# A change to a kernel

A Trainium2 kernel in Tile. Each change is traced through the code before it is run; then its result is given, and at the end why.

## The inputs

From the reference program:

~~~python
D_MODEL = 2048
BATCH = 1
SEQ = 512
DEPTH = 1
CHUNK = 64
EPS = 1e-6
MIX_WIDTH = D_MODEL
SSD_HEAD_DIM = 64
SSD_INNER = MIX_WIDTH // 2
SSD_HEADS = SSD_INNER // SSD_HEAD_DIM
SSD_GROUPS = 2
SSD_STATE = 128
SSD_CONV = 4
SSD_CONV_DIM = SSD_INNER + 2 * SSD_GROUPS * SSD_STATE
FOX_HEAD_DIM = 64
FOX_INNER = MIX_WIDTH - SSD_INNER
FOX_HEADS = FOX_INNER // FOX_HEAD_DIM
Q_BLOCK = 128
PEER_HEADS = 8
PEER_N_KEYS = 128
PEER_N_EXPERTS = PEER_N_KEYS * PEER_N_KEYS
PEER_KEY_DIM = 256
PEER_TOPK = 16
PEER_TOKEN_BLOCK = 128
IN_SPLITS = (SSD_INNER, SSD_CONV_DIM, SSD_HEADS, FOX_INNER, FOX_INNER, FOX_INNER, FOX_HEADS)
IN_PROJ_DIM = sum(IN_SPLITS)
kernel_name = "hymba_ssd_fox_peer_block"
_drawn_inputs = setup_inputs
def setup_inputs(seed: int = 0) -> dict:
    key = jax.random.key(seed)
    ks = jax.random.split(key, 20)
    f32 = jnp.float32
    nrm = lambda k, shape: jax.random.normal(k, shape, f32)
    dt0 = jnp.exp(jax.random.uniform(ks[5], (SSD_HEADS,), f32, np.log(1e-3), np.log(1e-1)))
    return {
        "x": nrm(ks[0], (BATCH, SEQ, D_MODEL)),
        "ln1_w": 1.0 + 0.02 * nrm(ks[1], (D_MODEL,)),
        "w_in": nrm(ks[2], (D_MODEL, IN_PROJ_DIM)) * D_MODEL ** -0.5,
        "conv_w": nrm(ks[3], (SSD_CONV, SSD_CONV_DIM)) * SSD_CONV ** -0.5,
        "conv_b": 0.02 * nrm(ks[4], (SSD_CONV_DIM,)),
        "dt_bias": dt0 + jnp.log(-jnp.expm1(-dt0)),
        "a_log": jnp.log(jax.random.uniform(ks[6], (SSD_HEADS,), f32, 1.0, 16.0)),
        "d_skip": 1.0 + 0.1 * nrm(ks[7], (SSD_HEADS,)),
        "ssd_norm_w": 1.0 + 0.02 * nrm(ks[8], (SSD_INNER,)),
        "fox_f_bias": jnp.linspace(1.0, 6.0, FOX_HEADS, dtype=f32) + 0.1 * nrm(ks[9], (FOX_HEADS,)),
        "w_out": nrm(ks[10], (MIX_WIDTH, D_MODEL)) * MIX_WIDTH ** -0.5,
        "ln2_w": 1.0 + 0.02 * nrm(ks[11], (D_MODEL,)),
        "peer_wq": nrm(ks[12], (D_MODEL, PEER_HEADS * PEER_KEY_DIM)) * D_MODEL ** -0.5,
        "peer_k1": nrm(ks[13], (PEER_HEADS, PEER_N_KEYS, PEER_KEY_DIM // 2)) * (PEER_KEY_DIM // 2) ** -0.5,
        "peer_k2": nrm(ks[14], (PEER_HEADS, PEER_N_KEYS, PEER_KEY_DIM // 2)) * (PEER_KEY_DIM // 2) ** -0.5,
        "peer_u": nrm(ks[15], (PEER_N_EXPERTS, D_MODEL)) * D_MODEL ** -0.5,
        "peer_v": nrm(ks[16], (PEER_N_EXPERTS, D_MODEL)) * PEER_HEADS ** -0.5,
        "lnf_w": 1.0 + 0.02 * nrm(ks[17], (D_MODEL,)),
    }
def setup_inputs(seed=0):
    import zlib
    import numpy as np
    out = dict(_drawn_inputs(seed))
    spreads = {}
    factors = {'ssd_norm_w': 8.366, 'lnf_w': 22.492, 'ln2_w': 14.494}
    for name, (base, spread) in spreads.items():
        noise = np.random.default_rng([zlib.crc32(name.encode()), seed]).standard_normal(out[name].shape)
        drawn = base * np.exp(spread * noise) if base else spread * noise
        out[name] = __import__('jax').numpy.asarray(drawn.astype(out[name].dtype))
    for name, factor in factors.items():
        out[name] = (out[name] * factor).astype(out[name].dtype)
    return out
~~~

## The kernel

This version passes the check below. Parts that the changes do not touch are left out, as marked.

~~~python
from contextlib import ExitStack
import numpy as np
import concourse.bass as bass
import concourse.tile as tile
from concourse import mybir
from concourse.masks import make_identity
F32 = mybir.dt.float32
F32R = mybir.dt.float32r
BF16 = mybir.dt.bfloat16
U32 = mybir.dt.uint32
AF = mybir.ActivationFunctionType
OP = mybir.AluOpType
AX = mybir.AxisListType
PSUM = bass.MemoryType.PSUM
DRAM = bass.MemoryType.DRAM
P = 128
T = 512
NT = 4
D = 2048
KC = 16
EPS = 1e-6
H = 16
HD = 64
PH = 8
TOPK = 16
NE = 16384
DT = 3
DN = DT * P
GB = 4
TG = 32
NTG = DN // TG
NEG = -3.0e38
LATE = 11
G_FIRST = 0.6
G_LAST = 0.6
LAG = 1
SIDE0 = -20.0
SIDE = 1.6
CAND = [16, 8, 5, 4, 3, 2, 2, 2] + [1] * 8
COFF = [int(s) for s in np.cumsum([0] + CAND)]
NCAND = COFF[-1]
B_DTF, B_SSD, B_QK, NWT = 0, 1, 13, 29
def bcast(ap, offset, dims):
    return bass.AP(tensor=ap.tensor, offset=ap.offset + offset, ap=[[0, P]] + dims)
class K:
    def __init__(self, tc, io, out, stop=None, dbg=None):
        self.tc, self.nc, self.io, self.out = tc, tc.nc, io, out
        self.stop, self.dbg = stop, dbg or {}
    def pool(self, es, name, bufs=1, space=None, **kw):
        if space is not None:
            kw["space"] = space
        if space is not DRAM:
            kw["reuse_waits"] = "tile"
        return es.enter_context(self.tc.tile_pool(name=name, bufs=bufs, **kw))
    def wload(self, src, shape, eng):
        nc = self.nc
        br, bh, bl = self.w_bufs
        raw = self.wp.tile(shape, F32, name="w_raw", tag="w_raw", bufs=br)
        nc.sync.dma_start(raw, src)
        hi = self.wp.tile(shape, F32R, name="w_hi", tag="w_hi", bufs=bh)
        lo = self.wp.tile(shape, F32R, name="w_lo", tag="w_lo", bufs=bl)
        nc.scalar.activation(hi, raw, AF.Copy)
        sub = eng.tensor_sub(lo, raw, hi.bitcast(F32))
        if eng is nc.gpsimd:
            self.pace = sub.ins
        else:
            self.pace_v = sub.ins
        return hi, lo
    def wpieces(self, src, n, piece, engines=None):
        nk, w = piece
        for i, k0 in enumerate(range(0, n, nk)):
            eng = engines[i % len(engines)] if engines else self.nc.vector
            hi, lo = self.wload(src[:, k0:k0 + nk, :], [P, nk, w], eng)
            for k in range(nk):
                yield k0 + k, hi[:, k, :], lo[:, k, :]
    def project_t(self, src, Th, Tl, ps=None):
        nc = self.nc
        if ps is None:
            ps = self.pp.tile([P, T], F32, name="mm", tag="mm", bufs=4)
        for kc, wh, wl in self.wpieces(src, KC, (8, P)):
            nc.tensor.matmul(ps, wh, Th[:, kc, :], start=(kc == 0), stop=False)
            nc.tensor.matmul(ps, wh, Tl[:, kc, :], start=False, stop=False)
            nc.tensor.matmul(ps, wl, Th[:, kc, :], start=False, stop=(kc == KC - 1))
        return ps
    def project_n(self, src, Th, Tl):
        nc = self.nc
        ps = [self.pp.tile([P, 512], F32, name="mm", tag="mm", bufs=4) for _ in range(NT)]
        for kc, wh, wl in self.wpieces(src, KC, (2, 512)):
            for t in range(NT):
                s = slice(t * P, (t + 1) * P)
                nc.tensor.matmul(ps[t], Th[:, kc, s], wh, start=(kc == 0), stop=False)
                nc.tensor.matmul(ps[t], Th[:, kc, s], wl, start=False, stop=False)
                nc.tensor.matmul(ps[t], Tl[:, kc, s], wh, start=False, stop=(kc == KC - 1))
        return ps
    def rstd(self, pool, ss, n, w, tag):
        nc = self.nc
        v = pool.tile([P, w], F32, name="rs_v", tag=tag + "v", bufs=2)
        r = pool.tile([P, w], F32, name="rs_r", tag=tag + "r", bufs=2)
        q = pool.tile([P, w], F32, name="rs_q", tag=tag + "q", bufs=2)
        nc.vector.tensor_scalar(v, ss, 1.0 / n, EPS, op0=OP.mult, op1=OP.add)
        nc.gpsimd.tensor_tensor(r, v, self.mhalf[:, :w], op=OP.pow)
        nc.vector.tensor_mul(q, r, r)
        nc.vector.tensor_mul(q, q, v)
        nc.vector.tensor_scalar(q, q, -0.5, 1.5, op0=OP.mult, op1=OP.add)
        nc.vector.tensor_mul(r, r, q)
        return r
    def to_T(self, src, t, Th, Tl, k0=0, n=KC):
        nc = self.nc
        for b in range(0, n, 4):
            tp = self.pp.tile([P, 4, P], F32, name="tp", tag="tp", bufs=2)
            for j in range(4):
                nc.tensor.transpose(tp[:, j, :], src[:, (b + j) * P:(b + j + 1) * P], self.ident)
            hs = Th[:, k0 + b:k0 + b + 4, t * P:(t + 1) * P]
            nc.scalar.activation(hs, tp, AF.Copy)
            nc.vector.tensor_sub(Tl[:, k0 + b:k0 + b + 4, t * P:(t + 1) * P], tp, hs.bitcast(F32))
    def lnrow(self, w):
        r = self.bp.tile([P, D], F32, name="lnrow", tag="lnrow", bufs=1)
        self.nc.sync.dma_start(r, bcast(w, 0, [[1, D]]))
        return r
    def new_T(self):
        return (self.tpool.tile([P, KC, T], F32R, name="T_hi", tag="T_hi", bufs=1),
                self.tpool.tile([P, KC, T], F32R, name="T_lo", tag="T_lo", bufs=1))
    def build(self):
        tc, nc = self.tc, self.nc
        with ExitStack() as es:
# ... lines 126 to 129 left out
            with ExitStack() as es_mid:
                with ExitStack() as es2:
# ... lines 132 to 134 left out
                    with ExitStack() as es3:
                        self.bp = self.pool(es3, "big")
                        self.front()
                        if self.stop == "front":
                            return
                        self.mid_split()
                    self.mid_out(es_mid)
                self.t2 = self.pool(es, "t2")
                self.sx = self.pool(es, "sx")
                self.mid_norm()
            self.wp = self.pool(es, "wpool2")
# ... lines 146 to 152 left out
    def dump(self, name, tile_ap):
        if name in self.dbg:
            self.nc.sync.dma_start(self.dbg[name], tile_ap)
    def consts(self):
        nc, io, cp = self.nc, self.io, self.cp
        self.ident = cp.tile([P, P], F32, name="ident")
        make_identity(nc, self.ident)
        self.identb = cp.tile([P, P], BF16, name="identb")
        nc.vector.tensor_copy(self.identb, self.ident)
        self.maskb = cp.tile([P, P], BF16, name="maskb")
# ... lines 163 to 165 left out
        self.maskT = cp.tile([P, P], F32, name="maskT")
# ... lines 167 to 169 left out
        self.iota = cp.tile([P, P], F32, name="iota")
        nc.gpsimd.iota(self.iota, pattern=[[1, P]], base=0, channel_multiplier=0,
                       allow_small_or_imprecise_dtypes=True)
        self.mhalf = cp.tile([P, 4], F32, name="mhalf")
        nc.vector.memset(self.mhalf, -0.5)
        self.convw = cp.tile([P, 12, 4], F32, name="convw")
        nc.scalar.dma_start(self.convw, io["conv_w"])
        self.convb = cp.tile([P, 12], F32, name="convb")
        nc.scalar.dma_start(self.convb, io["conv_b"])
        self.bias = cp.tile([64, 1], F32, name="bias")
# ... lines 180 to 182 left out
        self.sgn = cp.tile([64, 1], F32, name="sgn")
        nc.vector.memset(self.sgn[0:32, :], 1.0)
        nc.vector.memset(self.sgn[32:64, :], -1.0)
        self.alog = cp.tile([16, 1], F32, name="alog")
        nc.scalar.dma_start(self.alog, io["a_log"])
        self.dskip = cp.tile([P, H], F32, name="dskip")
        nc.scalar.dma_start(self.dskip, bcast(io["d_skip"], 0, [[1, H]]))
    def front(self):
        tc, nc, io = self.tc, self.nc, self.io
        Th, Tl = self.new_T()
        self.mixn = self.bp.tile([P, NT, 1024], F32, name="mixn", tag="mixn")
        self.mixf = self.bp.tile([P, 8, T], F32, name="mixf", tag="mixf")
        ln1 = self.lnrow(io["ln1_w"])
        with ExitStack() as es:
            xp = self.pool(es, "xp")
            for t in range(NT):
                xt = xp.tile([P, D], F32, name="xt", tag="xt", bufs=2)
                nc.sync.dma_start(xt, io["x"][t])
                jk = xp.tile([P, D], BF16, name="jk", tag="jk", bufs=2)
                ss = xp.tile([P, 1], F32, name="ss", tag="ss", bufs=2)
                nc.scalar.activation(jk, xt, AF.Square, accum_out=ss)
                r = self.rstd(xp, ss, D, 1, "n1")
                nc.vector.scalar_tensor_tensor(xt, xt, r, ln1, op0=OP.mult, op1=OP.mult)
                self.to_T(xt, t, Th, Tl)
            self.dtf(Th, Tl, xp)
        with ExitStack() as es:
            sp = self.pool(es, "ssd")
            for g in range(2):
                self.ssd(g, Th, Tl, sp)
        self.fox_v(Th, Tl)
        with ExitStack() as es:
            fp = self.pool(es, "fox")
            for hp in range(8):
                self.fox(hp, Th, Tl, fp)
        self.dump("mixn", self.mixn)
        self.dump("mixf", self.mixf)
    def dtf(self, Th, Tl, xp):
        nc, io, cp = self.nc, self.io, self.cp
        ps = self.project_t(io["wT"][B_DTF], Th, Tl)
        N = 64
        new = lambda n: xp.tile([N, T], F32, name=n, tag=n)
        v, e, s, s2, p = new("dv"), new("de"), new("dsx"), new("ds2"), new("dp")
        nc.vector.tensor_scalar(v, ps[:N, :], self.bias, self.sgn, op0=OP.add, op1=OP.mult)
        nc.vector.scalar_tensor_tensor(e, v, -1.0, v, op0=OP.mult, op1=OP.max)
        nc.scalar.activation(e, e, AF.Exp, scale=-1.0)
        nc.vector.tensor_scalar(s, e, 2.0, None, op0=OP.add)
        nc.vector.reciprocal(s, s)
        nc.vector.tensor_mul(s, s, e)
        nc.vector.tensor_mul(s2, s, s)
        nc.vector.tensor_scalar(p, s2, 1.0 / 19, None, op0=OP.mult)
        for c in (17, 15, 13, 11, 9, 7, 5, 3):
            nc.vector.scalar_tensor_tensor(p, p, 1.0 / c, s2, op0=OP.add, op1=OP.mult)
        nc.vector.scalar_tensor_tensor(p, p, 1.0, s, op0=OP.add, op1=OP.mult)
        nc.vector.tensor_scalar(p, p, 2.0, None, op0=OP.mult)
        sp = xp.tile([N, T], F32, name="softp")
        nc.vector.scalar_tensor_tensor(sp, v, 0.0, p, op0=OP.max, op1=OP.add)
        ab = xp.tile([N, T], F32, name="ab")
        nc.vector.memset(ab, 0.0)
        A = xp.tile([16, 1], F32, name="Aneg")
        nc.scalar.activation(A, self.alog, AF.Exp)
        nc.vector.tensor_scalar(e[0:16, :], sp[0:16, :], A, -1.0, op0=OP.mult, op1=OP.mult)
        ones = xp.tile([N, T], F32, name="ones", tag="ones")
        nc.vector.memset(ones, 1.0)
        for c in range(NT):
            s_ = slice(c * P, (c + 1) * P)
            nc.vector.tensor_tensor_scan(ab[0:16, s_], ones[0:16, s_], e[0:16, s_], 0.0,
                                         op0=OP.mult, op1=OP.add)
        nc.vector.tensor_tensor_scan(ab[32:48, :], ones[32:48, :], sp[32:48, :], 0.0,
                                     op0=OP.mult, op1=OP.subtract)
        self.rows = self.dp.tile([N, T], F32, name="rows")
        nc.scalar.dma_start(self.rows, ab)
        self.nab = cp.tile([P, NT, N], F32, name="nab")
        self.nsp = cp.tile([P, NT, N], F32, name="nsp")
        for src, dst in ((ab, self.nab), (sp, self.nsp)):
            tp = self.pp.tile([P, NT, N], F32, name="tp", tag="tp", bufs=2)
            for c in range(NT):
                nc.tensor.transpose(tp[:, c, :], src[:, c * P:(c + 1) * P], self.ident[:N, :N])
            nc.vector.tensor_copy(dst, tp)
        self.eac = cp.tile([P, NT, H], F32, name="eac")
        nc.scalar.activation(self.eac, self.nab[:, :, 0:16], AF.Exp)
        self.dump("ab", ab)
        self.dump("sp", sp)
    def conv(self, blk, ps, pool, tag):
        nc = self.nc
        acc = pool.tile([P, T], F32, name="cv_" + tag, tag="cv_" + tag, bufs=2 if tag == "x" else 1)
        w = lambda k: self.convw[:, blk, k:k + 1]
        nc.vector.tensor_scalar(acc, ps, w(3), self.convb[:, blk:blk + 1], op0=OP.mult, op1=OP.add)
        for k in range(3):
            n = 3 - k
            nc.vector.scalar_tensor_tensor(acc[:, n:], ps[:, :T - n], w(k), acc[:, n:],
                                           op0=OP.mult, op1=OP.add)
        nc.scalar.activation(acc, acc, AF.Silu)
        return acc
    def ssd(self, g, Th, Tl, sp):
        nc, io = self.nc, self.io
        wT = io["wT"]
        b0 = B_SSD + 6 * g
        R = 8
        CT = self.conv(10 + g, self.project_t(wT[b0 + 1], Th, Tl), sp, "C")
        BT = self.conv(8 + g, self.project_t(wT[b0], Th, Tl), sp, "B")
        Bn = sp.tile([P, NT, P], F32, name="Bn", tag="Bn")
        tp = self.pp.tile([P, NT, P], F32, name="tp", tag="tp", bufs=2)
# ... lines 285 to 287 left out
        xs = sp.tile([P, NT, 512], F32, name="xs", tag="xs")
        for j in range(4):
            xT = self.conv(4 * g + j, self.project_t(wT[b0 + 2 + j], Th, Tl), sp, "x")
            tp = self.pp.tile([P, NT, P], F32, name="tp", tag="tp", bufs=2)
# ... lines 292 to 298 left out
        nw = sp.tile([P, 512], F32, name="nw", tag="nw")
        nc.sync.dma_start(nw, bcast(io["ssd_norm_w"], g * 512, [[1, 512]]))
        ss = sp.tile([P, NT], F32, name="sss", tag="sss")
# ... lines 302 to 304 left out
        for c in range(NT):
            arow = sp.tile([P, R, P], F32, name="arow", tag="arow", bufs=1)
# ... lines 307 to 309 left out
            cd = sp.tile([P, R], F32, name="cd", tag="cd", bufs=2)
            dc = sp.tile([P, R], F32, name="dc", tag="dc", bufs=2)
# ... lines 312 to 317 left out
            cb = self.pp.tile([P, P], F32, name="at", tag="at", bufs=2)
            cs = slice(c * P, (c + 1) * P)
            nc.tensor.matmul(cb, BT[:, cs], CT[:, cs], start=True, stop=True)
            cbm = sp.tile([P, P], F32, name="cbm", tag="cbm", bufs=2)
            nc.vector.tensor_mul(cbm, cb, self.maskT)
            M = sp.tile([P, R, P], F32, name="M", tag="M", bufs=1)
            nc.vector.tensor_mul(M, arow, cbm[:, None, :].to_broadcast([P, R, P]))
            xdt = sp.tile([P, 512], F32, name="xdt", tag="xdt", bufs=1)
            nc.vector.tensor_mul(hv(xdt), hv(xs[:, c, :]), hb(dtn))
            yd = self.pp.tile([P, 512], F32, name="at", tag="at", bufs=2)
# ... lines 328 to 330 left out
            y = sp.tile([P, 512], F32, name="y", tag="y", bufs=2)
            nc.vector.tensor_mul(hv(y), hv(xs[:, c, :]), hb(self.dskip[:, g * R:(g + 1) * R]))
            nc.vector.tensor_add(y, y, yd)
            if c:
                yo = self.pp.tile([P, 512], F32, name="at", tag="at", bufs=2)
                nc.tensor.matmul(yo, CT[:, cs], prev, start=True, stop=True)
                tmp = sp.tile([P, 512], F32, name="yt", tag="yt", bufs=1)
                nc.vector.tensor_mul(hv(tmp), hv(yo), hb(self.eac[:, c, g * R:(g + 1) * R]))
                nc.vector.tensor_add(y, y, tmp)
            if c < NT - 1:
                nc.vector.tensor_mul(hv(xdt), hv(xdt), hb(dc))
                st = self.pp.tile([P, 512], F32, name="at", tag="at", bufs=2)
                nc.tensor.matmul(st, Bn[:, c, :], xdt, start=True, stop=True)
                new = sp.tile([P, 512], F32, name="prev", tag="prev", bufs=2)
# ... lines 345 to 356 left out
    def fox_v(self, Th, Tl):
        nc = self.nc
        self.vn = self.bp.tile([P, NT, 1024], F32, name="vn", tag="vn")
        for i in range(2):
            ps = self.project_n(self.io["wN"][2 + i], Th, Tl)
            for t in range(NT):
                nc.scalar.activation(self.vn[:, t, i * 512:(i + 1) * 512], ps[t], AF.Copy)
    def fox(self, hp, Th, Tl, fp):
        nc, io = self.nc, self.io
        q = fp.tile([P, T], F32, name="fq", tag="fq", bufs=2)
        k = fp.tile([P, T], F32, name="fk", tag="fk", bufs=2)
        nc.scalar.activation(q, self.project_t(io["wT"][B_QK + 2 * hp], Th, Tl), AF.Copy, scale=HD ** -0.5)
        nc.scalar.activation(k, self.project_t(io["wT"][B_QK + 2 * hp + 1], Th, Tl), AF.Copy)
        yT = self.pp.tile([P, T], F32, name="mm", tag="mm", bufs=4)
        for hh in range(2):
            h = 2 * hp + hh
            rs = slice(hh * HD, (hh + 1) * HD)
            crow = fp.tile([P, T], F32, name="crow", tag="crow", bufs=2)
            nc.sync.dma_start(crow, bcast(self.rows, (32 + h) * T, [[1, T]]))
            pT = fp.tile([P, NT, T], F32, name="pT", tag="pT", bufs=2)
            for t in range(NT):
                qe = (t + 1) * P
                S = self.pp.tile([P, T], F32, name="at", tag="at", bufs=2)
                ts_ = slice(t * P, qe)
                nc.tensor.matmul(S[:, :qe], q[rs, ts_], k[rs, :qe], start=True, stop=False,
                                 skip_group_check=True)
                nc.tensor.matmul(S[:, ts_], self.identb, self.maskb, start=False, stop=True,
                                 skip_group_check=True)
                pr = fp.tile([P, T], F32, name="pr", tag="pr", bufs=3)
                nc.vector.scalar_tensor_tensor(pr[:, :qe], S[:, :qe], self.nab[:, t, 32 + h:33 + h],
                                               crow[:, :qe], op0=OP.add, op1=OP.subtract)
                mx = fp.tile([P, 1], F32, name="mx", tag="mx", bufs=4)
                nc.vector.tensor_reduce(mx, pr[:, :qe], axis=AX.X, op=OP.max, negate=True)
                sm = fp.tile([P, 1], F32, name="sm", tag="sm", bufs=4)
                nc.scalar.activation(pr[:, :qe], pr[:, :qe], AF.Exp, bias=mx, accum_out=sm)
                nc.vector.reciprocal(sm, sm)
                nc.vector.tensor_scalar(pr[:, :qe], pr[:, :qe], sm, None, op0=OP.mult)
                tp = self.pp.tile([P, NT, P], F32, name="tp", tag="tp", bufs=2)
                for c in range(t + 1):
                    nc.tensor.transpose(tp[:, c, :], pr[:, c * P:(c + 1) * P], self.ident)
                nc.scalar.activation(pT[:, :t + 1, ts_], tp[:, :t + 1, :], AF.Copy)
                for c in range(t + 1):
                    nc.tensor.matmul(yT[rs, ts_], self.vn[:, c, h * HD:(h + 1) * HD], pT[:, c, ts_],
                                     start=(c == 0), stop=(c == t), skip_group_check=True)
        nc.vector.tensor_copy(self.mixf[:, hp, :], yT)
    def mid_split(self):
        nc = self.nc
        self.mixT = Th, Tl = self.new_T()
        for t in range(NT):
            self.to_T(self.mixn[:, t, :], t, Th, Tl, 0, 8)
        for c in range(8):
            nc.scalar.activation(Th[:, 8 + c, :], self.mixf[:, c, :], AF.Copy)
            nc.vector.tensor_sub(Tl[:, 8 + c, :], self.mixf[:, c, :], Th[:, 8 + c, :].bitcast(F32))
    def mid_out(self, es):
        nc, io = self.nc, self.io
        mp = self.mp = self.pool(es, "mid", side="right")
        self.ln2 = mp.tile([P, D], F32, name="ln2")
        nc.sync.dma_start(self.ln2, bcast(io["ln2_w"], 0, [[1, D]]))
        self.x1d = [self.dp.tile([P, D], F32, name=f"x1d{t}") for t in range(NT)]
        self.x1 = x1 = [mp.tile([P, D], F32, name=f"x1_{t}") for t in range(NT)]
        self.ss2 = ss = [mp.tile([P, 4], F32, name=f"ss2_{t}") for t in range(NT)]
        for dc in range(4):
            cs = slice(dc * 512, (dc + 1) * 512)
            for t in range(NT):
                nc.sync.dma_start(x1[t][:, cs], io["x"][t][:, cs])
            ps = self.project_n(io["wo"][dc], *self.mixT)
            for t in range(NT):
                nc.vector.tensor_add(x1[t][:, cs], x1[t][:, cs], ps[t])
                nc.scalar.dma_start(self.x1d[t][:, cs], x1[t][:, cs])
                jk = mp.tile([P, 512], BF16, name="jk2", tag="jk2", bufs=2)
                nc.scalar.activation(jk, x1[t][:, cs], AF.Square, accum_out=ss[t][:, dc:dc + 1])
    def mid_norm(self):
        nc, mp, x1 = self.nc, self.mp, self.x1
        self.T2 = [self.t2.tile([P, KC, DN], F32R, name=f"T2{n}") for n in "hl"]
        self.T3 = [self.sx.tile([P, KC, P], F32R, name=f"T3{n}", tag="row", bufs=2) for n in "hl"]
        self.h2n = self.sx.tile([P, D], F32, name="h2n")
        for t in range(NT):
            sm = mp.tile([P, 1], F32, name="sm2", tag="sm2", bufs=2)
            nc.vector.reduce_sum(sm, self.ss2[t], axis=AX.X)
            r = self.rstd(mp, sm, D, 1, "n2")
            o = self.h2n if t == DT else x1[t]
            nc.vector.scalar_tensor_tensor(o, x1[t], r, self.ln2, op0=OP.mult, op1=OP.mult)
            if t < DT:
                self.to_T(o, t, *self.T2)
            else:
                self.to_T(o, 0, *self.T3)
    def scores(self, tk):
        nc, io = self.nc, self.io
        kT = self.sx.tile([P, 16, P], F32, name="kT", tag="S", bufs=4)
        nc.sync.dma_start(kT, io["kT"])
        v = [tk.tile([P, PH, 2, TOPK], F32, name=f"tk_v{t}") for t in range(NT)]
        iu = [tk.tile([P, PH, 2, TOPK], U32, name=f"tk_iu{t}") for t in range(NT)]
        for c4 in range(4):
            qp = [self.pp.tile([P, DN], F32, name="mm", tag="mm", bufs=4) for _ in range(4)]
            q3 = self.pp.tile([P, 512], F32, name="at", tag="at", bufs=2)
            for kc, wh, wl in self.wpieces(io["wq"][c4], KC, (2, 512), (nc.vector, nc.gpsimd)):
                f, l = kc == 0, kc == KC - 1
                for j in range(4):
                    c = slice(j * P, (j + 1) * P)
                    nc.tensor.matmul(qp[j], wh[:, c], self.T2[0][:, kc, :], start=f, stop=False)
                    nc.tensor.matmul(qp[j], wh[:, c], self.T2[1][:, kc, :], start=False, stop=False)
                    nc.tensor.matmul(qp[j], wl[:, c], self.T2[0][:, kc, :], start=False, stop=l)
                nc.tensor.matmul(q3, self.T3[0][:, kc, :], wh, start=f, stop=False)
                nc.tensor.matmul(q3, self.T3[0][:, kc, :], wl, start=False, stop=False)
                nc.tensor.matmul(q3, self.T3[1][:, kc, :], wh, start=False, stop=l)
            qn = tk.tile([P, 512], F32, name="qn", tag="tk_oh", bufs=5)
            nc.scalar.activation(qn, q3, AF.Copy)
            tp = self.pp.tile([P, 4, P], F32, name="tp", tag="tp", bufs=2)
            for j in range(4):
                nc.tensor.transpose(tp[:, j, :], qn[:, j * P:(j + 1) * P], self.ident)
            for j in range(4):
                hh = c4 * 4 + j
                q = tk.tile([P, T], F32, name="pq", tag="tk_oh", bufs=5)
                nc.scalar.activation(q[:, :DN], qp[j], AF.Copy)
                nc.scalar.activation(q[:, DN:], tp[:, j, :], AF.Copy)
                sp = self.pp.tile([P, NT, P], F32, name="at", tag="at", bufs=2)
                for t in range(NT):
                    nc.tensor.matmul(sp[:, t, :], q[:, t * P:(t + 1) * P], kT[:, hh, :], start=True, stop=True)
                S = tk.tile([P, NT, P], F32, name="S", tag="tk_oh", bufs=5)
                nc.scalar.activation(S, sp, AF.Copy)
                for t in (3, 0, 1, 2):
                    self.top16(tk, S[:, t, :], v[t][:, hh // 2, hh % 2, :], iu[t][:, hh // 2, hh % 2, :], "mr1")
        return v, iu
    def top16(self, pool, S, v, i, tag):
        nc = self.nc
        w = S.shape[-1]
        s2 = pool.tile([P, w], F32, name="mr", tag=tag, bufs=2)
        nc.vector.max(out=v[:, 0:8], in_=S)
        nc.vector.max_index(out=i[:, 0:8], in_max=v[:, 0:8], in_values=S)
        nc.vector.match_replace(out=s2, in_to_replace=v[:, 0:8], in_values=S, imm_value=NEG)
        nc.vector.max(out=v[:, 8:16], in_=s2)
        nc.vector.max_index(out=i[:, 8:16], in_max=v[:, 8:16], in_values=s2)
    def topk(self, t, up, v, iu, res):
        nc = self.nc
        new = lambda n, shape, dt=F32, b=1: up.tile(shape, dt, name=n, tag=n, bufs=b)
# ... lines 492 to 496 left out
        for src, dst in ((v, cand), (ix, code)):
# ... lines 498 to 523 left out
        sm = new("tk_sm", [P, PH])
        nc.vector.reduce_sum(sm, g, axis=AX.X)
# ... lines 526 to 533 left out
    def gates(self, t, up, res):
        nc = self.nc
        new = lambda n, shape, dt=F32, b=1: up.tile(shape, dt, name=n, tag=n, bufs=b)
# ... lines 537 to 542 left out
        def turn():
            tp = self.pp.tile([P, 3, P], F32, name="tp", tag="tp", bufs=2)
            for j, src in enumerate((fi[:, 0, :], fi[:, 1, :], res["g"])):
                nc.tensor.transpose(tp[:, j, :], src, self.ident)
            nc.scalar.activation(tr, tp, AF.Copy)
        yield 1.0, turn
        yield None, None
        for p in range(P // TG):
            gb = [self.sx.tile([P, 64, TG], F32, name="gb", tag="S", bufs=4) for _ in range(2)]
            for k4 in range(0, TG, 4):
                A = up.tile([P, 4, P], F32, name="ga_A", tag="tk_oh", bufs=5)
                B = up.tile([P, 4, P], F32, name="ga_B", tag="tk_oh", bufs=5)
# ... lines 555 to 560 left out
                def mm(A=A, B=B, k4=k4, gb=gb, p=p):
                    tag = "at" if k4 % 8 else "tp"
                    ps = self.pp.tile([P, 4, P], F32, name=tag, tag=tag, bufs=2)
                    for k in range(4):
                        nc.tensor.matmul(ps[:, k, :], B[:, k, :], A[:, k, :], start=True, stop=True)
                    for i in range(2):
                        nc.scalar.activation(gb[i][:, :, k4:k4 + 4],
                                             ps[:, :, i * 64:(i + 1) * 64].rearrange("p k n -> p n k"), AF.Copy)
                    if k4 + 4 == TG:
                        for i in range(2):
                            nc.scalar.dma_start(self.Gd[:, t * (P // TG) + p, i * 64:(i + 1) * 64, :], gb[i])
                yield 1.6, mm
    def gather(self):
        nc, io = self.nc, self.io
        act = self.cp.tile([P, P], F32, name="act")
        def rows(src, j):
            row = self.sx.tile([P, D], F32, name="row", tag="row", bufs=2)
            with self.tc.issue_after(self.pace):
                nc.gpsimd.indirect_dma_start(out=row, out_offset=None, in_=src,
                                             in_offset=bass.IndirectOffsetOnAxis(ap=self.idx3[:, j:j + 1], axis=0))
            return row
        def dot(row, j):
            nc.vector.scalar_tensor_tensor(row, row, 1.0, self.h2n, op0=OP.mult, op1=OP.mult,
                                           accum_out=act[:, j:j + 1])
        def add(row, j):
            nc.vector.scalar_tensor_tensor(self.x2[DT], row, act[:, j:j + 1], self.x2[DT],
                                           op0=OP.mult, op1=OP.add)
        for src, use in ((io["u"], dot), (io["v"], add)):
# ... lines 589 to 599 left out
    def peer_init(self):
        self.NG = P // GB
        self.Gd = self.dp.tile([P, NTG, P, TG], F32, name="Gd")
        self.Ad = {}
        self.idx3 = self.cp.tile([P, P], U32, name="idx3")
        self.g3 = self.cp.tile([P, P], F32, name="g3")
        self.ga = None
        self.left = 2 * P
        self.todo = LATE * GB * (G_FIRST + G_LAST) + (self.NG - LATE) * GB * 2
        self.owed = 0.0
    def tick(self, share=1.0):
        self.todo -= share
        if self.ga is None:
            return
        self.owed += share * self.left / max(self.todo - 2, 1)
        while self.owed >= 1 and self.left:
            self.owed -= 1
            self.left -= 1
            next(self.ga, None)
    def up(self, gi, engines, side=None):
        nc = self.nc
        Th, Tl = self.T2
        A = self.sx.tile([P, GB, DN], F32, name="A", tag="A", bufs=2)
        for i in range(GB):
            ps = self.pp.tile([P, DN], F32, name="at", tag="at", bufs=2) if side is None else \
                self.pp.tile([P, DN], F32, name="mm", tag="mm", bufs=4)
# ... lines 626 to 634 left out
    def peer_prologue(self, tk, top):
# ... lines 636 to 657 left out
        m, state, later = main(), {"due": SIDE0, "on": True}, []
        def side():
            for w in later[:]:
                w[0] -= 1
# ... lines 662 to 674 left out
        with self.tc.manual_schedule(engines={nc.tensor.engine}):
            while state["on"]:
                A = self.up(gi, (nc.gpsimd,), side)
                self.Ad[gi] = self.dp.tile([P, GB, DN], F32, name=f"Ad{gi}")
# ... lines 679 to 681 left out
    def down(self, gi, A, fu, share=1.0):
        nc, io = self.nc, self.io
        G = fu.tile([P, NTG, GB, TG], F32, name="G", tag="G", bufs=1)
# ... lines 685 to 687 left out
        Wh = fu.tile([P, GB, DN], F32R, name="Wh", tag="Wh", bufs=2)
        Wl = fu.tile([P, GB, DN], F32R, name="Wl", tag="Wl", bufs=2)
        nc.scalar.activation(Wh, A, AF.Copy)
        nc.vector.tensor_sub(Wl, A, Wh.bitcast(F32))
        rows = io["v"][gi * GB * P:(gi + 1) * GB * P, :].rearrange("(b p) d -> p b d", p=P)
        for dc in range(4):
# ... lines 694 to 696 left out
            for t in range(DT):
                ps = self.pp.tile([P, 512], F32, name="mm", tag="mm", bufs=4)
# ... lines 699 to 706 left out
    def peer(self, es, first):
        nc, io = self.nc, self.io
        fu = self.pool(es, "fu")
        self.x2 = [self.sx.tile([P, D], F32, name="x2", tag="S", bufs=4) for _ in range(NT)]
        for t in range(NT):
            nc.scalar.dma_start(self.x2[t], self.x1d[t])
        before = None
        for gi in range(first, self.NG):
            A = self.up(gi, (nc.vector, nc.gpsimd))
# ... lines 716 to 718 left out
        for gi in range(first):
            A = self.sx.tile([P, GB, DN], F32, name="A", tag="A", bufs=2)
# ... lines 721 to 726 left out
        lnf = self.sx.tile([P, D], F32, name="lnf", tag="row", bufs=2)
        nc.scalar.dma_start(lnf, bcast(io["lnf_w"], 0, [[1, D]]))
        for t in (DT,) + tuple(range(DT)):
            x2 = self.x2[t]
            sm = fu.tile([P, 1], F32, name="sm3", tag="sm3", bufs=2)
            jk = self.sx.tile([P, D], BF16, name="jk3", tag="row", bufs=2)
# ... lines 733 to 736 left out
def build(tc, io, out, stop=None, dbg=None):
    K(tc, io, out, stop, dbg).build()
def layout(a):
# ... lines 740 to 750 left out
    t3 = lambda m: m.reshape(KC, P, -1).transpose(1, 0, 2)
# ... lines 752 to 755 left out
    out["wo"] = np.stack([t3(f["w_out"][:, i * 512:(i + 1) * 512]) for i in range(4)])
# ... lines 757 to 770 left out
def kernel(**inputs):
# ... lines 772 to 774 left out
    arrays, io = {}, {}
    for name, a in layout(inputs).items():
        arrays[f"in_{name}_dram"] = a
        io[name] = nc.dram_tensor(f"in_{name}_dram", a.shape, mybir.dt.from_np(a.dtype),
                                  kind="ExternalInput").ap()
    out = nc.dram_tensor("out_0_dram", (NT, P, D), F32, kind="ExternalOutput").ap()
# ... lines 781 to 785 left out
~~~

## The check

Each version is built for the chip and then run in the instruction-level simulator with its race detector on. The run must end, and the outputs must be finite and agree with the reference within bounds. A version can fail by a data race, a semaphore race, a deadlock, NaN or inf, wrong values, a read of memory that it has not written, or a refusal by the build. The simulator fills memory that was never written with NaN and refuses most reads of bytes that still belong to an earlier tile. Tile gives a tile its slot at its first write; tiles of one tag take their slots in the order in which the code first writes them, while other ready work may be reordered; a deadlock over slots is found when the kernel is built.

## Change 1, to the kernel above

~~~diff
--- before.py
+++ after.py
@@ -73,16 +73,17 @@
             hi, lo = self.wload(src[:, k0:k0 + nk, :], [P, nk, w], eng)
             for k in range(nk):
                 yield k0 + k, hi[:, k, :], lo[:, k, :]
-    def project_t(self, src, Th, Tl, ps=None):
-        nc = self.nc
-        if ps is None:
-            ps = self.pp.tile([P, T], F32, name="mm", tag="mm", bufs=4)
+    def project_t(self, src, Th, Tl, slot=None):
+        nc = self.nc
+        ps = self.pp.tile([P, T], F32, name="mm", tag="mm", bufs=4)
         for kc, wh, wl in self.wpieces(src, KC, (8, P)):
             nc.tensor.matmul(ps, wh, Th[:, kc, :], start=(kc == 0), stop=False)
             nc.tensor.matmul(ps, wh, Tl[:, kc, :], start=False, stop=False)
             nc.tensor.matmul(ps, wl, Th[:, kc, :], start=False, stop=(kc == KC - 1))
+            if slot and kc % 4 == 3:
+                slot()
         return ps
-    def project_n(self, src, Th, Tl):
+    def project_n(self, src, Th, Tl, slot=None):
         nc = self.nc
         ps = [self.pp.tile([P, 512], F32, name="mm", tag="mm", bufs=4) for _ in range(NT)]
         for kc, wh, wl in self.wpieces(src, KC, (2, 512)):
@@ -91,6 +92,8 @@
                 nc.tensor.matmul(ps[t], Th[:, kc, s], wh, start=(kc == 0), stop=False)
                 nc.tensor.matmul(ps[t], Th[:, kc, s], wl, start=False, stop=False)
                 nc.tensor.matmul(ps[t], Tl[:, kc, s], wh, start=False, stop=(kc == KC - 1))
+            if slot:
+                slot(kc)
         return ps
     def rstd(self, pool, ss, n, w, tag):
         nc = self.nc
@@ -134,12 +137,10 @@
                     self.tpool = self.pool(es2, "tpool")
                     with ExitStack() as es3:
                         self.bp = self.pool(es3, "big")
-                        self.front()
-                        if self.stop == "front":
-                            return
-                        self.mid_split()
-                    self.mid_out(es_mid)
-                self.t2 = self.pool(es, "t2")
+                        with ExitStack() as es_fox:
+                            self.front(es_fox)
+                            first = self.mid_first()
+                    self.mid(es_mid, es, first)
                 self.sx = self.pool(es, "sx")
                 self.mid_norm()
             self.wp = self.pool(es, "wpool2")
@@ -187,33 +188,42 @@
         nc.scalar.dma_start(self.alog, io["a_log"])
         self.dskip = cp.tile([P, H], F32, name="dskip")
         nc.scalar.dma_start(self.dskip, bcast(io["d_skip"], 0, [[1, H]]))
-    def front(self):
+    def front(self, es_fox):
         tc, nc, io = self.tc, self.nc, self.io
         Th, Tl = self.new_T()
         self.mixn = self.bp.tile([P, NT, 1024], F32, name="mixn", tag="mixn")
         self.mixf = self.bp.tile([P, 8, T], F32, name="mixf", tag="mixf")
-        ln1 = self.lnrow(io["ln1_w"])
         with ExitStack() as es:
             xp = self.pool(es, "xp")
             for t in range(NT):
-                xt = xp.tile([P, D], F32, name="xt", tag="xt", bufs=2)
-                nc.sync.dma_start(xt, io["x"][t])
-                jk = xp.tile([P, D], BF16, name="jk", tag="jk", bufs=2)
-                ss = xp.tile([P, 1], F32, name="ss", tag="ss", bufs=2)
-                nc.scalar.activation(jk, xt, AF.Square, accum_out=ss)
-                r = self.rstd(xp, ss, D, 1, "n1")
-                nc.vector.scalar_tensor_tensor(xt, xt, r, ln1, op0=OP.mult, op1=OP.mult)
-                self.to_T(xt, t, Th, Tl)
+                xt = xp.tile([P, D], F32, name="xt", tag="xt", bufs=3)
+                jk = xp.tile([P, 512], BF16, name="jk", tag="jk", bufs=2)
+                ss = xp.tile([P, 5], F32, name="ss", tag="ss", bufs=2)
+                for c in range(4):
+                    cs = slice(c * 512, (c + 1) * 512)
+                    nc.sync.dma_start(xt[:, cs], io["x"][t][:, cs])
+                    nc.scalar.activation(jk, xt[:, cs], AF.Square, accum_out=ss[:, c:c + 1])
+                if t == 0:
+                    ln1 = self.lnrow(io["ln1_w"])
+                nc.vector.reduce_sum(ss[:, 4:5], ss[:, 0:4], axis=AX.X)
+                r = self.rstd(xp, ss[:, 4:5], D, 1, "n1")
+                for c in range(4):
+                    cs = slice(c * 512, (c + 1) * 512)
+                    nc.vector.scalar_tensor_tensor(xt[:, cs], xt[:, cs], r, ln1[:, cs], op0=OP.mult, op1=OP.mult)
+                    self.to_T(xt[:, cs], t, Th, Tl, 4 * c, 4)
             self.dtf(Th, Tl, xp)
         with ExitStack() as es:
             sp = self.pool(es, "ssd")
             for g in range(2):
                 self.ssd(g, Th, Tl, sp)
         self.fox_v(Th, Tl)
-        with ExitStack() as es:
-            fp = self.pool(es, "fox")
-            for hp in range(8):
-                self.fox(hp, Th, Tl, fp)
+        fp = self.pool(es_fox, "fox")
+        self.fox_steps = self.fox(fp)
+        qk = self.fox_qk(0, Th, Tl, fp, None)
+        for hp in range(8):
+            self.fox_in = (hp,) + qk
+            if hp < 7:
+                qk = self.fox_qk(hp + 1, Th, Tl, fp, lambda: next(self.fox_steps, None))
         self.dump("mixn", self.mixn)
         self.dump("mixf", self.mixf)
     def dtf(self, Th, Tl, xp):
@@ -361,85 +371,128 @@
             ps = self.project_n(self.io["wN"][2 + i], Th, Tl)
             for t in range(NT):
                 nc.scalar.activation(self.vn[:, t, i * 512:(i + 1) * 512], ps[t], AF.Copy)
-    def fox(self, hp, Th, Tl, fp):
+    def fox_qk(self, hp, Th, Tl, fp, slot):
         nc, io = self.nc, self.io
         q = fp.tile([P, T], F32, name="fq", tag="fq", bufs=2)
         k = fp.tile([P, T], F32, name="fk", tag="fk", bufs=2)
-        nc.scalar.activation(q, self.project_t(io["wT"][B_QK + 2 * hp], Th, Tl), AF.Copy, scale=HD ** -0.5)
-        nc.scalar.activation(k, self.project_t(io["wT"][B_QK + 2 * hp + 1], Th, Tl), AF.Copy)
-        yT = self.pp.tile([P, T], F32, name="mm", tag="mm", bufs=4)
-        for hh in range(2):
+        nc.scalar.activation(q, self.project_t(io["wT"][B_QK + 2 * hp], Th, Tl, slot), AF.Copy, scale=HD ** -0.5)
+        nc.scalar.activation(k, self.project_t(io["wT"][B_QK + 2 * hp + 1], Th, Tl, slot), AF.Copy)
+        return q, k
+    def fox(self, fp):
+        nc = self.nc
+        waiting = []
+        def unit(hp, q, k, hh, t, crow, yT):
             h = 2 * hp + hh
             rs = slice(hh * HD, (hh + 1) * HD)
-            crow = fp.tile([P, T], F32, name="crow", tag="crow", bufs=2)
-            nc.sync.dma_start(crow, bcast(self.rows, (32 + h) * T, [[1, T]]))
-            pT = fp.tile([P, NT, T], F32, name="pT", tag="pT", bufs=2)
-            for t in range(NT):
-                qe = (t + 1) * P
-                S = self.pp.tile([P, T], F32, name="at", tag="at", bufs=2)
-                ts_ = slice(t * P, qe)
-                nc.tensor.matmul(S[:, :qe], q[rs, ts_], k[rs, :qe], start=True, stop=False,
-                                 skip_group_check=True)
-                nc.tensor.matmul(S[:, ts_], self.identb, self.maskb, start=False, stop=True,
-                                 skip_group_check=True)
-                pr = fp.tile([P, T], F32, name="pr", tag="pr", bufs=3)
-                nc.vector.scalar_tensor_tensor(pr[:, :qe], S[:, :qe], self.nab[:, t, 32 + h:33 + h],
-                                               crow[:, :qe], op0=OP.add, op1=OP.subtract)
-                mx = fp.tile([P, 1], F32, name="mx", tag="mx", bufs=4)
-                nc.vector.tensor_reduce(mx, pr[:, :qe], axis=AX.X, op=OP.max, negate=True)
-                sm = fp.tile([P, 1], F32, name="sm", tag="sm", bufs=4)
-                nc.scalar.activation(pr[:, :qe], pr[:, :qe], AF.Exp, bias=mx, accum_out=sm)
-                nc.vector.reciprocal(sm, sm)
-                nc.vector.tensor_scalar(pr[:, :qe], pr[:, :qe], sm, None, op0=OP.mult)
-                tp = self.pp.tile([P, NT, P], F32, name="tp", tag="tp", bufs=2)
-                for c in range(t + 1):
-                    nc.tensor.transpose(tp[:, c, :], pr[:, c * P:(c + 1) * P], self.ident)
-                nc.scalar.activation(pT[:, :t + 1, ts_], tp[:, :t + 1, :], AF.Copy)
-                for c in range(t + 1):
-                    nc.tensor.matmul(yT[rs, ts_], self.vn[:, c, h * HD:(h + 1) * HD], pT[:, c, ts_],
-                                     start=(c == 0), stop=(c == t), skip_group_check=True)
-        nc.vector.tensor_copy(self.mixf[:, hp, :], yT)
-    def mid_split(self):
-        nc = self.nc
+            qe = (t + 1) * P
+            ts_ = slice(t * P, qe)
+            S = self.pp.tile([P, T], F32, name="at", tag="at", bufs=2)
+            nc.tensor.matmul(S[:, :qe], q[rs, ts_], k[rs, :qe], start=True, stop=False, skip_group_check=True)
+            nc.tensor.matmul(S[:, ts_], self.identb, self.maskb, start=False, stop=True, skip_group_check=True)
+            pr = fp.tile([P, T], F32, name="pr", tag="pr", bufs=4)
+            nc.vector.scalar_tensor_tensor(pr[:, :qe], S[:, :qe], self.nab[:, t, 32 + h:33 + h],
+                                           crow[:, :qe], op0=OP.add, op1=OP.subtract)
+            mx = fp.tile([P, 1], F32, name="mx", tag="mx", bufs=4)
+            nc.vector.tensor_reduce(mx, pr[:, :qe], axis=AX.X, op=OP.max, negate=True)
+            sm = fp.tile([P, 1], F32, name="sm", tag="sm", bufs=4)
+            nc.scalar.activation(pr[:, :qe], pr[:, :qe], AF.Exp, bias=mx, accum_out=sm)
+            nc.vector.reciprocal(sm, sm)
+            nc.vector.tensor_scalar(pr[:, :qe], pr[:, :qe], sm, None, op0=OP.mult)
+            yield
+            yield
+            tp = self.pp.tile([P, NT, P], F32, name="tp", tag="tp", bufs=2)
+            for c in range(t + 1):
+                nc.tensor.transpose(tp[:, c, :], pr[:, c * P:(c + 1) * P], self.ident)
+            pT = fp.tile([P, NT, P], F32, name="pT", tag="pT", bufs=3)
+            nc.scalar.activation(pT[:, :t + 1, :], tp[:, :t + 1, :], AF.Copy)
+            yield
+            for c in range(t + 1):
+                nc.tensor.matmul(yT[rs, ts_], self.vn[:, c, h * HD:(h + 1) * HD], pT[:, c, :],
+                                 start=(c == 0), stop=(c == t), skip_group_check=True)
+            if hh == 1 and t == NT - 1:
+                nc.vector.tensor_copy(self.mixf[:, hp, :], yT)
+        def advance():
+            for u in waiting[:]:
+                if next(u, 0) == 0:
+                    waiting.remove(u)
+        while True:
+            hp, q, k = self.fox_in
+            yT = self.pp.tile([P, T], F32, name="mm", tag="mm", bufs=4)
+            for hh in range(2):
+                crow = fp.tile([P, T], F32, name="crow", tag="crow", bufs=2)
+                nc.sync.dma_start(crow, bcast(self.rows, (32 + 2 * hp + hh) * T, [[1, T]]))
+                for t in range(NT):
+                    advance()
+                    waiting.append(unit(hp, q, k, hh, t, crow, yT))
+                    next(waiting[-1])
+                    yield
+            if hp == 7:
+                break
+        while waiting:
+            advance()
+            yield
+    def mid_first(self):
+        nc, io = self.nc, self.io
         self.mixT = Th, Tl = self.new_T()
+        def split(slot, c):
+            nc.scalar.activation(Th[:, slot, :], self.mixf[:, c, :], AF.Copy)
+            nc.vector.tensor_sub(Tl[:, slot, :], self.mixf[:, c, :], Th[:, slot, :].bitcast(F32))
+        for c in range(7):
+            split(c, c)
+        def slot(kc):
+            if kc < 4:
+                for t in (2 * (kc % 2), 2 * (kc % 2) + 1):
+                    self.to_T(self.mixn[:, t, (kc // 2) * 512:(kc // 2 + 1) * 512], t, Th, Tl, 7 + 4 * (kc // 2), 4)
+            if next(self.fox_steps, 0) == 0 and not done:
+                done.append(1)
+                split(15, 7)
+        done = []
+        self.xin = self.bp.tile([P, NT, 512], F32, name="xin", tag="lnrow", bufs=1)
         for t in range(NT):
-            self.to_T(self.mixn[:, t, :], t, Th, Tl, 0, 8)
-        for c in range(8):
-            nc.scalar.activation(Th[:, 8 + c, :], self.mixf[:, c, :], AF.Copy)
-            nc.vector.tensor_sub(Tl[:, 8 + c, :], self.mixf[:, c, :], Th[:, 8 + c, :].bitcast(F32))
-    def mid_out(self, es):
+            nc.sync.dma_start(self.xin[:, t, :], io["x"][t][:, 0:512])
+        return self.project_n(io["wo"][0], Th, Tl, slot)
+    def mid(self, es, es_t2, first):
         nc, io = self.nc, self.io
+        self.t2 = self.pool(es_t2, "t2", side="right")
         mp = self.mp = self.pool(es, "mid", side="right")
-        self.ln2 = mp.tile([P, D], F32, name="ln2")
-        nc.sync.dma_start(self.ln2, bcast(io["ln2_w"], 0, [[1, D]]))
+        ln2 = mp.tile([P, D], F32, name="ln2")
+        nc.sync.dma_start(ln2, bcast(io["ln2_w"], 0, [[1, D]]))
         self.x1d = [self.dp.tile([P, D], F32, name=f"x1d{t}") for t in range(NT)]
         self.x1 = x1 = [mp.tile([P, D], F32, name=f"x1_{t}") for t in range(NT)]
-        self.ss2 = ss = [mp.tile([P, 4], F32, name=f"ss2_{t}") for t in range(NT)]
+        self.ss2 = ss = mp.tile([P, NT, 4], F32, name="ss2")
         for dc in range(4):
             cs = slice(dc * 512, (dc + 1) * 512)
+            if dc:
+                for t in range(NT):
+                    nc.sync.dma_start(x1[t][:, cs], io["x"][t][:, cs])
+            ps = self.project_n(io["wo"][dc], *self.mixT) if dc else first
             for t in range(NT):
-                nc.sync.dma_start(x1[t][:, cs], io["x"][t][:, cs])
-            ps = self.project_n(io["wo"][dc], *self.mixT)
-            for t in range(NT):
-                nc.vector.tensor_add(x1[t][:, cs], x1[t][:, cs], ps[t])
+                nc.vector.tensor_add(x1[t][:, cs], x1[t][:, cs] if dc else self.xin[:, t, :], ps[t])
                 nc.scalar.dma_start(self.x1d[t][:, cs], x1[t][:, cs])
                 jk = mp.tile([P, 512], BF16, name="jk2", tag="jk2", bufs=2)
-                nc.scalar.activation(jk, x1[t][:, cs], AF.Square, accum_out=ss[t][:, dc:dc + 1])
+                nc.scalar.activation(jk, x1[t][:, cs], AF.Square, accum_out=ss[:, t, dc:dc + 1])
+                eng = nc.gpsimd if dc < 3 else nc.vector
+                eng.tensor_mul(x1[t][:, cs], x1[t][:, cs], ln2[:, cs])
     def mid_norm(self):
         nc, mp, x1 = self.nc, self.mp, self.x1
         self.T2 = [self.t2.tile([P, KC, DN], F32R, name=f"T2{n}") for n in "hl"]
         self.T3 = [self.sx.tile([P, KC, P], F32R, name=f"T3{n}", tag="row", bufs=2) for n in "hl"]
         self.h2n = self.sx.tile([P, D], F32, name="h2n")
+        sm = mp.tile([P, NT], F32, name="sm2")
+        nc.vector.reduce_sum(sm, self.ss2, axis=AX.X)
+        r = self.rstd(mp, sm, D, NT, "n2")
         for t in range(NT):
-            sm = mp.tile([P, 1], F32, name="sm2", tag="sm2", bufs=2)
-            nc.vector.reduce_sum(sm, self.ss2[t], axis=AX.X)
-            r = self.rstd(mp, sm, D, 1, "n2")
             o = self.h2n if t == DT else x1[t]
-            nc.vector.scalar_tensor_tensor(o, x1[t], r, self.ln2, op0=OP.mult, op1=OP.mult)
-            if t < DT:
-                self.to_T(o, t, *self.T2)
-            else:
-                self.to_T(o, 0, *self.T3)
+            for c in range(4):
+                cs = slice(c * 512, (c + 1) * 512)
+                if c < 2:
+                    nc.scalar.activation(o[:, cs], x1[t][:, cs], AF.Copy, scale=r[:, t:t + 1])
+                else:
+                    nc.vector.tensor_scalar(o[:, cs], x1[t][:, cs], r[:, t:t + 1], None, op0=OP.mult)
+                if t < DT:
+                    self.to_T(o[:, cs], t, *self.T2, 4 * c, 4)
+                else:
+                    self.to_T(o[:, cs], 0, *self.T3, 4 * c, 4)
     def scores(self, tk):
         nc, io = self.nc, self.io
         kT = self.sx.tile([P, 16, P], F32, name="kT", tag="S", bufs=4)
@@ -753,7 +806,8 @@
     out["wT"] = np.stack([t3(c) for c in cols])
     nat = [w[:, s:s + 512] for s in (0, 512, 4624, 5136)]
     out["wN"] = np.stack([t3(c) for c in nat])
-    out["wo"] = np.stack([t3(f["w_out"][:, i * 512:(i + 1) * 512]) for i in range(4)])
+    order = [8, 9, 10, 11, 12, 13, 14, 0, 1, 2, 3, 4, 5, 6, 7, 15]
+    out["wo"] = np.stack([t3(f["w_out"][:, i * 512:(i + 1) * 512])[:, order, :] for i in range(4)])
     out["wq"] = np.stack([t3(f["peer_wq"][:, i * 512:(i + 1) * 512]) for i in range(4)])
     out["x"] = f["x"].reshape(NT, P, D)
     out["conv_w"] = f["conv_w"].reshape(4, 12, P).transpose(2, 1, 0)
~~~

### Trace

1. The hunks, in order.
   - `project_t`: drops `ps=`, gains `slot`, called where `kc % 4 == 3`. One "mm" bank.
   - `project_n`: gains `slot(kc)` after every kc. Four "mm" banks.
   - `build`: `es_fox` spans `front` and `mid_first`; `mid` runs after `es3` closes.
   - `front`: `xt` gets 3 buffers, the norm runs in 512-column pieces, and the fox work becomes a generator driven by `slot`.
   - `fox_qk`, `fox`: units cut by `yield`; tags at, tp, mm, pr (4), pT (3), crow (2).
   - `mid_first`: new T pair, split, `xin` (tag lnrow), first output projection.
   - `mid`, `mid_norm`: ln2 multiplied in early, one rstd for four blocks, T2 pool on the right.
   - `layout`: the k chunks of `wo` are reordered.

2. `front`, first loop. `ss` is [P, 5]; columns 0 to 3 come from the four `accum_out`, then `reduce_sum(ss[:, 4:5], ss[:, 0:4])` fills column 4. `ln1` is made at t = 0 before its first use. `to_T(xt[:, cs], t, Th, Tl, 4 * c, 4)` makes one group of four transposes into chunks 4c to 4c+3, so all 16 are covered. Is the reused `jk` a hazard? It is only written, by ScalarE alone, and Tile orders those writes with waits. This part is closed by those lines.

3. Chunk order. `order` puts w_out chunks 8..14 in slots 0..6, 0..7 in slots 7..14, and 15 in slot 15. `split(c, c)` fills 0..6 from mixf. `to_T(..., 7 + 4 * (kc // 2), 4)` gives slots 7..10 at kc 0 (t 0, 1) and kc 1 (t 2, 3), and 11..14 at kc 2 and 3. `split(15, 7)` fills 15. Slot 7 is read at kc = 7, after kc = 3 has written the last of them. The mapping agrees.

4. Counting fox steps. Each `project_t` calls `slot` at kc 3, 7, 11, 15, four times, so a `fox_qk` with a slot makes 8 steps. `fox_qk(0, ...)` has `None`. The heads 1..7 have slots: 7 × 8 = 56 steps. The generator yields once per (hh, t), 8 per hp. Steps 0..55 therefore start all units of hp 0..6. With `self.fox_in = (7,) + qk` set and no further `fox_qk`, step 56, the first of hp 7, falls in `mid_first`, at `slot(0)`.

5. Delay within a unit. The creating `next` runs to the first `yield`; step +1 reaches the second; step +2 does the transposes and `pT`; step +3 does the yT matmuls. So the first write of yT for hp n is at step 8n + 3, and its copy to mixf at step 8n + 10, since the last unit starts at 8n + 7. For hp 0: written at step 3, copied at 10. For hp 3: 27 and 34. For hp 6: 51 and 58. For hp 7: 59 and 66.

6. Does `split(6, 6)` find its data? `for c in range(7): split(c, c)` is issued after step 55 and before step 56. The copy `nc.vector.tensor_copy(self.mixf[:, hp, :], yT)` for hp 6 comes at step 58, in `slot(2)`. No earlier line writes `mixf[:, 6, :]`. The split thus reads chunk 6 before any write; Tile's tracking would order the later copy after that read, not before it. This is a read of unwritten memory, if a simulation is reached. hp 5 is copied at step 50, so chunks 0..5 are sound.

7. PSUM slots of "mm" around `mid_first`. Every "mm" tile is one 2 KiB bank and the tag has `bufs=4`; with "tp" 2 and "at" 2 all 8 banks per partition that the Trainium skill's PSUM page gives are taken. At kc = 0 of `project_n` the first writes of `ps[0]`..`ps[3]` come in turn. yT of hp 6 is still live until step 58. Does that alone block? Three slots go to `ps[0..2]`, and `ps[3]` waits for the copy at step 58. The remaining hp 6 work needs "tp", `pT`, `vn` and its own yT, none of them from `ps[3]`; it may be taken ahead as ready work. The copy must follow `split(6, 6)`'s reads, which need only the new Th and Tl. This wait can end.

8. Then yT of hp 7. Its first write is at step 59, `slot(3)`, in code order after all four `ps` first writes at kc = 0. It is a fifth "mm" tile and needs one of `ps[0..3]` to be released. Who releases them? Their last reader is `nc.vector.tensor_add(x1[t][:, cs], ..., ps[t])` in `mid` with dc = 0, where `ps = first`. That add needs the accumulation finished, `stop=(kc == KC - 1)`, thus kc = 15, which reads `Th[:, 15, s]` and `Tl[:, 15, s]`.

9. What writes slot 15? At step 66 (`slot(10)`) the hp 7 copy is issued; the generator is exhausted at step 67 (`slot(11)`), so `split(15, 7)` is issued before kc = 15 and reads `mixf[:, 7, :]`. That comes from yT of hp 7. The circle is: yT(7) waits for a `ps` slot; `ps` waits for kc = 15; kc = 15 waits for `split(15, 7)`; that waits for the mixf copy; the copy waits for yT(7).

10. Could reordering break the circle? Slots of one tag follow the code's order of first writes, so yT(7) cannot go ahead of `ps[0..3]`. Every other edge is a read of data just produced. Could `yT = self.pp.tile(...)` reserve a slot at step 56? The slot is given at first write, and step 56 is itself after kc = 0's matmuls. Both readings leave five live tiles on four slots. A cycle over slots is found at the build.

11. Earlier heads for contrast. During `fox_qk` at most a draining yT, the current yT and one projection `ps`, plus one being evacuated, are live: at most four, and the projections need no fox result. No circle there.

12. Remaining places. `self.xin` belongs to `bp` and is read in `mid` after `es3` has closed, while the right-side pools may take those addresses. Whether the builder orders or rejects that cannot be read from the printed lines, and wp's sizes are left out, so no overlap can be formed; it stays a possible fault. `rstd(mp, sm, D, NT, "n2")` uses `mhalf[:, :4]`, which is [P, 4]. `eng.tensor_mul` on GpSimd has only SBUF operands. `x1d` is stored before the in-place ln2 multiply, with the write-after-read tracked. `scale=r[:, t:t + 1]` is a [P, 1] fp32 operand, which the Trainium skill's ScalarE page allows. These close.

13. Weighing. The slot circle of steps 8 to 10 holds on every schedule and is met in the build. The unwritten mixf chunk 6 of step 6 would be met only in a run, so it ranks second; the `xin` lifetime is only possible. The forecast is that the build reports a deadlock over the "mm" slots.

Verdict before the run: it deadlocks (chance of passing: 2 in 100).

### Result

The version deadlocked.

~~~text
DeadlockException: Deadlock detected!
Tile mm_4812 (needed by I-4959, InstMatmult from kernel.py::410) is waiting for a slot of tag 'mm' (without tag= or offset=, a tile's tag is its name) of pool 'ps' (bufs=4); all of that tag's slots are held by mm_4776, mm_4777, mm_4778, mm_4779.
Tile pT_5035 (needed by I-5036, InstActivation from kernel.py::407) is waiting for a slot of tag 'pT' (without tag= or offset=, a tile's tag is its name) of pool 'fox' (bufs=3); all of that tag's slots are held by pT_4920, pT_4963, pT_5002.
Tile tp_5098 (needed by I-5099, InstMatmult from kernel.py::405) is waiting for a slot of tag 'tp' (without tag= or offset=, a tile's tag is its name) of pool 'ps' (bufs=2); all of that tag's slots are held by tp_5030, tp_5070.
Tile w_hi_5368 (needed by I-5370, InstActivation from kernel.py::62) is waiting for a slot of tag 'w_hi' (without tag= or offset=, a tile's tag is its name) of pool 'wpool' (bufs=3); all of that tag's slots are held by w_hi_5231, w_hi_5308, w_hi_5338.
Tile w_raw_5456 (needed by I-5457, InstDMACopy from kernel.py::59) is waiting for a slot of tag 'w_raw' (without tag= or offset=, a tile's tag is its name) of pool 'wpool' (bufs=3); all of that tag's slots are held by w_raw_5366, w_raw_5396, w_raw_5426.
If the tiles on a line above must be live at the same time, raise bufs= for their tag or give some of them another tag.
  line 835, in kernel: with tile.TileContext(nc) as tc:
~~~

## Trying a fix

Steps 8 to 10 found it: mm_4812 is head 7's yT, and mm_4776 to mm_4779 are ps[0..3]. Moving ps[3] to "at" frees the fourth slot once head 6 is copied. Step 6's early split and step 12's xin lifetime are mended too.

~~~diff
--- before.py
+++ after.py
@@ -86,5 +86,6 @@
     def project_n(self, src, Th, Tl, slot=None):
         nc = self.nc
-        ps = [self.pp.tile([P, 512], F32, name="mm", tag="mm", bufs=4) for _ in range(NT)]
+        banks = [("mm", 4)] * 3 + [("at", 2) if slot else ("mm", 4)]
+        ps = [self.pp.tile([P, 512], F32, name=n, tag=n, bufs=b) for n, b in banks]
         for kc, wh, wl in self.wpieces(src, KC, (2, 512)):
             for t in range(NT):
@@ -438,5 +439,5 @@
             nc.scalar.activation(Th[:, slot, :], self.mixf[:, c, :], AF.Copy)
             nc.vector.tensor_sub(Tl[:, slot, :], self.mixf[:, c, :], Th[:, slot, :].bitcast(F32))
-        for c in range(7):
+        for c in range(6):
             split(c, c)
         def slot(kc):
@@ -447,8 +448,7 @@
                 done.append(1)
                 split(15, 7)
+            if kc == 2:
+                split(6, 6)
         done = []
-        self.xin = self.bp.tile([P, NT, 512], F32, name="xin", tag="lnrow", bufs=1)
-        for t in range(NT):
-            nc.sync.dma_start(self.xin[:, t, :], io["x"][t][:, 0:512])
         return self.project_n(io["wo"][0], Th, Tl, slot)
     def mid(self, es, es_t2, first):
@@ -463,10 +463,9 @@
         for dc in range(4):
             cs = slice(dc * 512, (dc + 1) * 512)
-            if dc:
-                for t in range(NT):
-                    nc.sync.dma_start(x1[t][:, cs], io["x"][t][:, cs])
+            for t in range(NT):
+                nc.sync.dma_start(x1[t][:, cs], io["x"][t][:, cs])
             ps = self.project_n(io["wo"][dc], *self.mixT) if dc else first
             for t in range(NT):
-                nc.vector.tensor_add(x1[t][:, cs], x1[t][:, cs] if dc else self.xin[:, t, :], ps[t])
+                nc.vector.tensor_add(x1[t][:, cs], x1[t][:, cs], ps[t])
                 nc.scalar.dma_start(self.x1d[t][:, cs], x1[t][:, cs])
                 jk = mp.tile([P, 512], BF16, name="jk2", tag="jk2", bufs=2)
~~~

Three ps tiles and one yT now fit the four "mm" slots; the S tiles of head 7 take turns in the other "at" slot, each released by its own vector read. Chunk 6 is copied at step 58, in slot(2), and split there before kc = 6. Loading x into x1 removes the read after the pool closes. No memory is added. Left-out lines, and other tiles that share addresses after a pool closes, remain the risk. Chance of passing: 80 in 100.

The patched version passed the check.

The run confirms that the three repairs together pass the check; it did not test any hunk alone, and the patched version was not run on a chip. The patch cures the slot circle. Where the text of the fix says head 6 and head 7, it means the head pairs `hp` 6 and 7. The patch gives up the early load of x columns 0 to 511 through `xin`, and leaves one "at" slot for the S tiles of pair 7. Whether `xin` would have failed stays unproven.

## Why change 1 failed

The rule comes from the check: a tile takes its slot at its first write, in code order within a tag, so a tile may not wait for a slot held by tiles whose release depends on that same tile's result. Here `yT` of pair 7 waited for a slot of `ps`, and `ps` could be released only after the chunk made from that `yT`. Before the change each `fox` call finished and copied its `yT` before the next pair, and `mid_split` and the `project_n` calls of `mid_out` followed all of them.

For chunk 6 the rule is that a read placed in the code before the write gets no dependency on it.

On a chip. The build stops while the instructions are being ordered, so no program exists and nothing reaches a chip.

The trace in hindsight. The forecast was right. Steps 8 to 10 decided it, and step 4's count holds. The message settles step 7's doubt: all four slots are held by `ps`, so the wait of `ps[3]` did end.

Step 6's second fault stands in the failing code but was not run, since the build stopped first; the patched version issues `split(6, 6)` at `kc == 2`, after the copy. Step 12's doubt about `xin` outliving its pool was not settled either: the patched version has no `xin`, and that step rested partly on left-out pool sizes.

To carry over. When a change interleaves a generator's work with a projection that holds every buffer of a tag, count the generator's remaining steps, and check whether work still inside it first writes a tile of that tag while any remaining chunk of the projection needs its result.
